# A change to a kernel

A Trainium2 kernel in raw Bass for eight cores. Each change is traced through the code before it is run; then its result is given, and at the end why.

## The reference

~~~python
import jax, jax.numpy as jnp
from jax import lax
import numpy as np
D_MODEL = 1024
BATCH = 2
SEQ = 8192
DEPTH = 1
MLA_HEADS = 8
MLA_Q_LORA = 256
MLA_KV_LORA = 128
MLA_NOPE_DIM = 64
MLA_ROPE_DIM = 32
MLA_V_DIM = 64
FOX_HEADS = 8
FOX_HEAD_DIM = 64
D_FF = 4 * D_MODEL
Q_BLOCK = 128
ROPE_THETA = 10000.0
NORM_EPS = 1e-6
MAX_POS_OFFSET = 1024
FORGET_BIAS_LO = 1.0
FORGET_BIAS_HI = 6.0
IN_SPLITS = (MLA_Q_LORA, MLA_KV_LORA, MLA_ROPE_DIM,
             FOX_HEADS * FOX_HEAD_DIM, FOX_HEADS * FOX_HEAD_DIM, FOX_HEADS * FOX_HEAD_DIM,
             FOX_HEADS, D_MODEL, D_MODEL)
D_IN = sum(IN_SPLITS)
FORGET_COL_START = sum(IN_SPLITS[:6])
kernel_name = "hybrid_mla_fox_gated_block"
def rms_norm(x, g):
    xf = x.astype(jnp.float32)
    y = xf * lax.rsqrt(jnp.mean(xf * xf, axis=-1, keepdims=True) + NORM_EPS)
    return (y * g.astype(jnp.float32)).astype(x.dtype)
def rope(x, positions):
    half = x.shape[-1] // 2
    inv_freq = ROPE_THETA ** (-jnp.arange(half, dtype=jnp.float32) / half)
    ang = positions.astype(jnp.float32)[:, None, :, None] * inv_freq
    cos, sin = jnp.cos(ang), jnp.sin(ang)
    xf = x.astype(jnp.float32)
    x1, x2 = xf[..., :half], xf[..., half:]
    out = jnp.concatenate([x1 * cos - x2 * sin, x2 * cos + x1 * sin], axis=-1)
    return out.astype(x.dtype)
def causal_block_attention(q, k, v, scale, log_f_cum=None):
    B, H, S, _ = q.shape
    dv = v.shape[-1]
    n_blocks = S // Q_BLOCK
    kf = k.astype(jnp.float32)
    vf = v.astype(jnp.float32)
    k_pos = jnp.arange(S)
    def one_block(i):
        start = i * Q_BLOCK
        qb = lax.dynamic_slice_in_dim(q, start, Q_BLOCK, axis=2).astype(jnp.float32)
        s = jnp.einsum('bhqd,bhkd->bhqk', qb, kf) * scale
        if log_f_cum is not None:
            fq = lax.dynamic_slice_in_dim(log_f_cum, start, Q_BLOCK, axis=2)
            s = s + fq[..., :, None] - log_f_cum[..., None, :]
        q_pos = start + jnp.arange(Q_BLOCK)
        mask = k_pos[None, :] <= q_pos[:, None]
        s = jnp.where(mask, s, -jnp.inf)
        p = jax.nn.softmax(s, axis=-1)
        return jnp.einsum('bhqk,bhkd->bhqd', p, vf)
    out = lax.map(one_block, jnp.arange(n_blocks))
    out = jnp.moveaxis(out, 0, 2).reshape(B, H, S, dv)
    return out.astype(v.dtype)
def split_heads(t, n_heads):
    B, S, _ = t.shape
    return t.reshape(B, S, n_heads, -1).transpose(0, 2, 1, 3)
def merge_heads(t):
    B, H, S, d = t.shape
    return t.transpose(0, 2, 1, 3).reshape(B, S, H * d)
def setup_inputs(seed: int = 0) -> dict:
    key = jax.random.key(seed)
    ks = jax.random.split(key, 20)
    L = DEPTH
    def w(k, shape, fan_in):
        return jax.random.normal(k, shape, jnp.float32) * fan_in ** -0.5
    def gain(k, shape):
        return 1.0 + 0.05 * jax.random.normal(k, shape, jnp.float32)
    x = jax.random.normal(ks[0], (BATCH, SEQ, D_MODEL), jnp.float32)
    offset = jax.random.randint(ks[1], (BATCH, 1), 0, MAX_POS_OFFSET, dtype=jnp.int32)
    positions = (offset + jnp.arange(SEQ, dtype=jnp.int32)[None, :]).astype(jnp.int32)
    b_in = 0.02 * jax.random.normal(ks[2], (L, D_IN), jnp.float32)
    forget_bias = jnp.linspace(FORGET_BIAS_LO, FORGET_BIAS_HI, FOX_HEADS, dtype=jnp.float32)
    b_in = b_in.at[:, FORGET_COL_START:FORGET_COL_START + FOX_HEADS].add(forget_bias)
    return {
        "x": x,
        "positions": positions,
        "ln_pre_mix": gain(ks[3], (L, D_MODEL)),
        "ln_post_mix": gain(ks[4], (L, D_MODEL)),
        "ln_pre_mlp": gain(ks[5], (L, D_MODEL)),
        "ln_post_mlp": gain(ks[6], (L, D_MODEL)),
        "w_in": w(ks[7], (L, D_MODEL, D_IN), D_MODEL),
        "b_in": b_in,
        "q_a_norm": gain(ks[8], (L, MLA_Q_LORA)),
        "w_uq": w(ks[9], (L, MLA_Q_LORA, MLA_HEADS * (MLA_NOPE_DIM + MLA_ROPE_DIM)), MLA_Q_LORA),
        "kv_a_norm": gain(ks[10], (L, MLA_KV_LORA)),
        "w_uk": w(ks[11], (L, MLA_KV_LORA, MLA_HEADS * MLA_NOPE_DIM), MLA_KV_LORA),
        "w_uv": w(ks[12], (L, MLA_KV_LORA, MLA_HEADS * MLA_V_DIM), MLA_KV_LORA),
        "w_o_mla": w(ks[13], (L, MLA_HEADS * MLA_V_DIM, D_MODEL), MLA_HEADS * MLA_V_DIM),
        "w_o_fox": w(ks[14], (L, FOX_HEADS * FOX_HEAD_DIM, D_MODEL), FOX_HEADS * FOX_HEAD_DIM),
        "w_out": w(ks[15], (L, D_MODEL, D_MODEL), D_MODEL),
        "w_ff1": w(ks[16], (L, D_MODEL, D_FF), D_MODEL),
        "w_ff2": w(ks[17], (L, D_FF, D_MODEL), D_FF),
    }
def reference(x, positions, ln_pre_mix, ln_post_mix, ln_pre_mlp, ln_post_mlp,
              w_in, b_in, q_a_norm, w_uq, kv_a_norm, w_uk, w_uv,
              w_o_mla, w_o_fox, w_out, w_ff1, w_ff2):
    split_idx = [int(v) for v in np.cumsum(IN_SPLITS)[:-1]]
    for l in range(DEPTH):
        h = rms_norm(x, ln_pre_mix[l])
        z = jnp.einsum('bsd,de->bse', h, w_in[l]) + b_in[l]
        (c_q, c_kv, k_r, fq, fk, fv, f_logit, ga_logit, gb_logit) = jnp.split(z, split_idx, axis=-1)
        c_q = rms_norm(c_q, q_a_norm[l])
        q_full = split_heads(jnp.einsum('bsr,re->bse', c_q, w_uq[l]), MLA_HEADS)
        q_nope, q_rot = q_full[..., :MLA_NOPE_DIM], q_full[..., MLA_NOPE_DIM:]
        q_rot = rope(q_rot, positions)
        c_kv = rms_norm(c_kv, kv_a_norm[l])
        k_nope = split_heads(jnp.einsum('bsr,re->bse', c_kv, w_uk[l]), MLA_HEADS)
        v_mla = split_heads(jnp.einsum('bsr,re->bse', c_kv, w_uv[l]), MLA_HEADS)
        k_rot = rope(k_r[:, None, :, :], positions)
        B, H, S, _ = k_nope.shape
        q_mla = jnp.concatenate([q_nope, q_rot], axis=-1)
        k_mla = jnp.concatenate([k_nope, jnp.broadcast_to(k_rot, (B, H, S, MLA_ROPE_DIM))], axis=-1)
        o_mla = causal_block_attention(q_mla, k_mla, v_mla, (MLA_NOPE_DIM + MLA_ROPE_DIM) ** -0.5)
        y_mla = jnp.einsum('bse,ed->bsd', merge_heads(o_mla), w_o_mla[l])
        q_fox = split_heads(fq, FOX_HEADS)
        k_fox = split_heads(fk, FOX_HEADS)
        v_fox = split_heads(fv, FOX_HEADS)
        log_f = jax.nn.log_sigmoid(f_logit.astype(jnp.float32))
        log_f_cum = jnp.cumsum(log_f, axis=1).transpose(0, 2, 1)
        o_fox = causal_block_attention(q_fox, k_fox, v_fox, FOX_HEAD_DIM ** -0.5, log_f_cum)
        y_fox = jnp.einsum('bse,ed->bsd', merge_heads(o_fox), w_o_fox[l])
        merged = jax.nn.sigmoid(ga_logit) * y_mla + jax.nn.sigmoid(gb_logit) * y_fox
        mix_out = jnp.einsum('bsd,de->bse', merged, w_out[l])
        x = x + rms_norm(mix_out, ln_post_mix[l])
        h2 = rms_norm(x, ln_pre_mlp[l])
        u = jnp.einsum('bsd,df->bsf', h2, w_ff1[l])
        m = jnp.einsum('bsf,fd->bsd', jnp.square(jax.nn.relu(u)), w_ff2[l])
        x = x + rms_norm(m, ln_post_mlp[l])
    return x
~~~

## The kernel

This version passes the check below. Parts that the changes do not touch are left out, as marked.

~~~python
import contextlib
import itertools
import types
import numpy as np
import ml_dtypes
import concourse.bass as bass
import concourse.mybir as mybir
from concourse.bass_utils import run_bass_kernel_spmd
F32 = mybir.dt.float32
BF16 = mybir.dt.bfloat16
I32 = mybir.dt.int32
AF = mybir.ActivationFunctionType
ALU = mybir.AluOpType
S = 8192
D = 1024
NOWN = 2048
DFF = 4096
MASKV = -3.0e5
RESCHED_SEGS = (0, 1)
EPS = 1e-6
PH_END = (0, 0.92, 0.95, 0.97)
ACT_SHARE = (0.7, 0.4, 0.2, 0.1)
PI = float(np.pi)
C_CQ, C_CKV, C_KR, C_FQ, C_FK, C_FV, C_F, C_GA, C_GB = 0, 256, 384, 416, 928, 1440, 1952, 1960, 2984
class Tok:
    __slots__ = ("writers", "readers", "gen_deps")
    def __init__(self, after=()):
        self.writers = list(after)
        self.readers = []
        self.gen_deps = list(after)
def _snap(f):
    if f.__closure__ is None:
        return f
    cells = []
    for c in f.__closure__:
        try:
            cells.append(types.CellType(c.cell_contents))
        except ValueError:
            cells.append(c)
    return types.FunctionType(f.__code__, f.__globals__, f.__name__, f.__defaults__, tuple(cells))
_DEF_N = {"pe": 512, "act": 512, "dve": 512, "pool": 1024, "sp": 512}
WINDOW = 700
LAT = 170.0
DMA_RATE = 230.0
DMA_FIX = 1900.0
class _Cap:
    def dma_start(self, out=None, in_=None, **kw):
        return max(out.nbytes(), in_.nbytes())
def _cost(eng, dma, n):
    if dma:
        return 560.0 if eng == "pool" else 320.0
    if n is None:
        n = _DEF_N[eng]
    if eng == "pe":
        return max(n, 64) / 2.4 + 3.0
    if eng == "act":
        return n / 1.2 + 100.0
    if eng == "dve":
        return n / 0.96 + 90.0
    if eng == "pool":
        return n / 0.46 + 150.0
    return 50.0
class Ins:
    __slots__ = ("eng", "fn", "idx", "deps", "sig", "signo", "dma", "dsem", "dval", "dprev", "cost", "seg", "bar", "nosig", "nb")
    def __init__(self, eng, fn, dma):
        self.eng = eng
        self.fn = fn
        self.dma = dma
        self.cost = 0.0
        self.seg = 0
        self.bar = False
        self.nosig = False
        self.nb = 0
        self.deps = []
        self.sig = False
        self.signo = 0
        self.dsem = None
        self.dval = 0
        self.dprev = None
class Prog:
    ENGS = ("pe", "act", "dve", "pool", "sp")
    NRING = 12
    def __init__(self):
        self.ins = []
        self.last = {e: None for e in self.ENGS}
        self.dmas_since_barrier = []
        self.seg = 0
    def _add(self, eng, fn, reads, writes, dma, cow=(), track=True, n=None):
        i = Ins(eng, _snap(fn), dma)
        i.idx = len(self.ins)
        i.cost = _cost(eng, dma, n)
        i.seg = self.seg
        i.nosig = not track
        deps = {}
        for t in reads:
            for w in t.writers:
                deps[w.idx] = w
        for t in writes:
            g = list(t.writers) + list(t.readers)
            for w in g:
                deps[w.idx] = w
# ... lines 102 to 117 left out
        if dma:
            i.nb = i.fn(_Cap())
# ... lines 120 to 123 left out
    def op(self, eng, fn, reads=(), writes=(), cow=(), track=True, n=None):
        return self._add(eng, fn, reads, writes, False, cow, track, n)
    def dma(self, q, fn, reads=(), writes=(), cow=()):
        return self._add(q, fn, reads, writes, True, cow)
    def reschedule(self, segs):
# ... lines 129 to 138 left out
        for k, i in enumerate(new):
            i.idx = k
    def _list_schedule(self, lst):
        bars = [i for i in lst if i.bar]
        ops = [i for i in lst if not i.bar]
        pos = {id(i): k for k, i in enumerate(ops)}
        users = [[] for _ in ops]
        indeg = [0] * len(ops)
        for k, i in enumerate(ops):
# ... lines 148 to 156 left out
        for k, i in enumerate(ops):
# ... lines 158 to 168 left out
        while remaining:
# ... lines 170 to 175 left out
            for e in stale:
# ... lines 177 to 180 left out
                for k in ready[e]:
                    if k >= lim:
                        continue
                    st = depready[k]
                    if ops[k].dma and hl > st:
                        st = hl
                    if st < ef:
                        st = ef
                    if cand is None or (st, k) < cand:
                        cand = (st, k)
# ... lines 191 to 197 left out
            st, k = pick
# ... lines 199 to 202 left out
            if i.dma:
                eng_free[e] = st + i.cost
                pipe = max(pipe, st + i.cost) + i.nb / DMA_RATE
                f = pipe + DMA_FIX
                dma_hist[e].append(f)
            else:
                f = st + i.cost
# ... lines 210 to 233 left out
        self.sim_fin = {id(i): fin[k] for k, i in enumerate(ops)}
# ... lines 235 to 321 left out
def build_program(dbg=False):
    nc = bass.Bass("TRN2", target_bir_lowering=False)
    P = Prog()
# ... lines 325 to 333 left out
    mask_h = din("maskT", [128, 64], BF16)
# ... lines 335 to 381 left out
    def bcast_rows(h, off, n):
        return bass.AP(h, off, [[0, 128], [1, n]])
    def colvec(h, off, nchunks, p=128):
        return bass.AP(h, off, [[1, p], [p, nchunks]])
    def mk_alloc(es, side="left"):
        def sb(name, shape, dt):
            return es.enter_context(nc.sbuf_tensor(name, list(shape), dt, side=side))
        return sb
    with contextlib.ExitStack() as es0:
# ... lines 391 to 395 left out
        ident = sb0("ident", [128, 128], BF16)
# ... lines 397 to 399 left out
        t_ident, t_identf, t_cst = [Tok() for _ in range(3)]
        gain_hs = [g_pre_mix_h, g_post_mix_h, g_pre_mlp_h, g_post_mlp_h]
        def load_gains(sbx, name, idxs, after=()):
            gt = sbx(name, [128, len(idxs), D], F32)
            tk = Tok(after)
            for k, gi in enumerate(idxs):
# ... lines 406 to 411 left out
        P.op("dve", lambda e: e.tensor_copy(out=ident[:], in_=identf[:]), [t_identf], [t_ident])
# ... lines 413 to 433 left out
        def normA(x_ap, x_tok, g_ap, g_tok, xn_t, ring):
            st, st_tok = new_stat()
            xk, xtok = ring.next()
            P.op("act", lambda e: e.activation(out=xn_t[:, xk, :], in_=x_ap, func=AF.Square, accum_out=st[:, 0:1]), [x_tok], [st_tok, xtok], n=1024)
            rstd_from_ss(st[:, 0:1], D, [st_tok], st[:, 2:4], st_tok)
            P.op("dve", lambda e: e.scalar_tensor_tensor(out=xn_t[:, xk, :], in0=x_ap, scalar=st[:, 2:3], in1=g_ap,
# ... lines 440 to 444 left out
        SP = [esPS.enter_context(nc.psum_tensor(f"sp{k}", [128, 1024], F32)) for k in range(2)]
# ... lines 446 to 453 left out
        y_all = y_own + [ybank(SP[k], 512 * h_, sp_toks[k][h_]) for k in range(2) for h_ in range(2)] + [ybank(OA[k], 0, oa_toks[k]) for k in range(2)]
# ... lines 455 to 457 left out
            return yb["list"][yb["i"] % len(yb["list"])]
        def normB(xn_t, xk, xtok, dst_ap, dst_tok):
            _, pb, ptok = ynext()
            for fc in range(8):
                P.op("pe", lambda e: e.transpose(out=pb[:, fc * 128:(fc + 1) * 128], in_=xn_t[:, xk, fc * 128:(fc + 1) * 128],
                                                identity=ident[:]), [xtok, t_ident], [ptok], n=128)
            evac_copy(dst_ap, pb.rearrange("p (c t) -> p c t", c=8), [ptok], [dst_tok], n=1024)
        NKV = 3
        NVV = 2
        NQ = 4
        KT = sbX("KT", [96, NKV, 2048], BF16)
        VV = sbX("VV", [128, NVV, 2080], BF16)
        QQ = sbX("QQ", [96, NQ, 512], BF16)
        k_toks = [Tok() for _ in range(NKV)]
        v_toks = [Tok() for _ in range(NVV)]
        q_toks = [Tok() for _ in range(NQ)]
        maskT = sbX("maskTs", [128, 64], BF16)
        t_mask = Tok()
        P.dma("sp", lambda e: e.dma_start(out=maskT[:], in_=mask_h.ap()), [], [t_mask])
        NPT = 4
        PT = sbX("PT", [128, NPT, 1024], BF16)
        PT_ring = Ring(NPT)
        osb = sbX("osb", [65, 2, 512], F32)
        osb_ring = Ring(2)
        def piece_groups(j, q):
            if q < j:
                banks = [[(b, 0, 512, False)] for b in range(16 * q, 16 * q + 16)]
            else:
                base = 16 * j
                banks = [[(base, 0, 512, True)]]
                for w in range(1, 8):
                    banks.append([(base + 16 - w, 512 - 32 * w, 32 * w, True), (base + w, 32 * w, 512 - 32 * w, True)])
                banks.append([(base + 8, 256, 256, True)])
            return [banks[i:i + 2] for i in range(0, len(banks), 2)]
        pieces = [(j, pr, q, a) for j in range(4) for pr in range(8) for q in range(j + 1) for a in range(2)]
        piece_no = {pc: k for k, pc in enumerate(pieces)}
        loaded = [0, 0]
        def q_slot(j, pr, a):
            return (2 * (j * 8 + pr) + a) % NQ
        def load_piece(k):
            j, pr, q, a = pieces[k]
            mixer, h = pr // 4, 2 * (pr % 4) + a
            s_ = k % NKV
            cols = slice(q * 2048, (q + 1) * 2048)
            if q == 0:
                qc = slice(j * 512, (j + 1) * 512)
                qs = q_slot(j, pr, a)
                if mixer == 0:
                    P.dma("sp", lambda e: e.dma_start(out=QQ[0:96, qs, :], in_=QTm[h, :, qc]), [t_Qm[j]], [q_toks[qs]])
                else:
                    P.dma("sp", lambda e: e.dma_start(out=QQ[0:64, qs, :], in_=QTf[h * 64:(h + 1) * 64, qc]), [t_Qf[j]], [q_toks[qs]])
                    P.dma("sp", lambda e: e.dma_start(out=QQ[64:70, qs, :], in_=bass.AP(QFX, h * NOWN + j * 512, [[8 * NOWN, 6], [1, 512]])), [t_Qx[j]], [], [q_toks[qs]])
            Km, tKm, Kx, tKx, dx = (KTm, t_Km, KR[:, cols], t_KR, 96) if mixer == 0 else (KTf, t_Kf, bass.AP(KFX, h * S + q * 2048, [[8 * S, 6], [1, 2048]]), t_Kx, 70)
            P.dma("sp", lambda e: e.dma_start(out=KT[0:64, s_, :], in_=Km[h * 64:(h + 1) * 64, cols]), [tKm[q]], [k_toks[s_]])
            P.dma("sp", lambda e: e.dma_start(out=KT[64:dx, s_, :], in_=Kx), [tKx[q]], [], [k_toks[s_]])
            if a == 0:
                vs = (k // 2) % NVV
                Vs, tV = (Vm, t_Vm) if mixer == 0 else (Vf, t_Vf)
                P.dma("sp", lambda e: e.dma_start(out=VV[:, vs, :], in_=Vs[pr % 4, :, q * 2080:(q + 1) * 2080]), [tV[q]], [v_toks[vs]])
        def loads_upto(k, lim):
            while loaded[0] <= k and loaded[0] < lim:
                load_piece(loaded[0])
                loaded[0] += 1
        LAG = 2
        infl = []
        sp_i = [-1]
        piece_lim = [0]
        def qk_exp(j, pr, q, a, grp, first, last):
            mixer = pr // 4
            dk = 96 if mixer == 0 else 70
            scale = float(96 ** -0.5) if mixer == 0 else 0.125
            qs = q_slot(j, pr, a)
            pn = piece_no[(j, pr, q, a)]
            ks = pn % NKV
            sp_i[0] += 1
            sp = sp_i[0] % 2
            st = sp_toks[sp]
            loads_upto(pn, len(pieces))
            tot = 0
            for bi, bank in enumerate(grp):
# ... lines 538 to 554 stand in the diff
            mixer, h = pr // 4, 2 * (pr % 4) + a
            u = mixer * 8 + h
            otok = oa_toks[a]
            pn = piece_no[(j, pr, q, a)]
            vs = (pn // 2) % NVV
            for bi, bank in enumerate(grp):
                off = bi * 512
                for ki, (kb, c0, N, win) in enumerate(bank):
                    st_ = first and bi == ki == 0
                    sp_ = last and bi == len(grp) - 1 and ki == len(bank) - 1
                    vo = ((kb % 16) * 2 + a) * 65
                    P.op("pe", lambda e: e.matmul(OA[a][0:65, c0:c0 + N], lhsT=VV[:, vs, vo:vo + 65], rhs=PT[:, pt_, off:off + N],
                                                  start=st_, stop=sp_), [pttok, v_toks[vs]], [otok], n=N)
                    off += N
            loads_upto(pn + NKV - 1, piece_lim[0])
            if last:
                sk, stok = osb_ring.next()
                P.op("dve", lambda e: e.tensor_copy(out=osb[:, sk, :], in_=OA[a][0:65, :]), [otok], [stok])
                P.dma("sp", lambda e: e.dma_start(out=OT[mixer, h * 64:(h + 1) * 64, j * 512:(j + 1) * 512], in_=osb[0:64, sk, :]), [stok], [], [t_OT[j]])
                P.dma("sp", lambda e: e.dma_start(out=DEN.ap()[j, u:u + 1, :], in_=osb[64:65, sk, :]), [stok], [], [t_DEN[j]])
        def x_steps(j):
            out = []
            for pr in range(8):
                for q in range(j + 1):
                    groups = piece_groups(j, q)
                    for a in range(2):
                        for gi, grp in enumerate(groups):
                            cols = sum(b[2] for bank in grp for b in bank)
                            def step(pr=pr, q=q, a=a, grp=grp, first=(q == 0 and gi == 0), last=(q == j and gi == len(groups) - 1)):
                                qk_exp(j, pr, q, a, grp, first, last)
                                if len(infl) > LAG:
                                    pv()
                            out.append((2 * cols / 2.4, step))
            return out
        def x_flush():
            while infl:
                pv()
        def merge(xs, ys, delay=0.0, end=0.97, after_y=None):
            tx, ty = sum(c for c, _ in xs), sum(c for c, _ in ys)
            i = k = 0
            dx, dy = 0.0, 0.0
            while i < len(xs) or k < len(ys):
                if k == len(ys) and after_y is not None:
                    after_y()
                    after_y = None
                fx = 2.0 if i >= len(xs) else (dx - delay * tx) / ((end - delay) * tx)
                fy = 3.0 if k >= len(ys) else dy / ty
                if fy <= fx:
                    dy += ys[k][0]
                    ys[k][1]()
                    k += 1
                else:
                    dx += xs[i][0]
                    xs[i][1]()
                    i += 1
        esY = contextlib.ExitStack()
        sbY = mk_alloc(esY)
        XS = 4
        xt = sbY("xt", [128, XS, D], F32)
        xt_ring = Ring(XS)
        xn = sbY("xn", [128, 2, D], BF16)
        xn_ring = Ring(2)
        hT = sbY("hT", [128, 2, 8, 512], BF16)
        hT_toks = [[Tok() for _ in range(4)] for _ in range(2)]
        gbcA, t_gbcA = load_gains(sbY, "gbcA", [0])
        hTo = sbY("hTo", [128, 8, 512], BF16)
        t_hTo = Tok()
        tilesA, normed = {}, {}
        def sA_load(p, t):
            r0 = p * 512
            k, tk = xt_ring.next()
            P.dma("sp", lambda e: e.dma_start(out=xt[:, k, :], in_=xb[r0 + t * 128:r0 + (t + 1) * 128, :]), [], [tk])
            tilesA[(p, t)] = (k, tk)
        def sA_normA(p, t):
            k, tk = tilesA[(p, t)]
            normed[(p, t)] = normA(xt[:, k, :], tk, gbcA[:, 0, :], t_gbcA, xn, xn_ring)
        def sA_normB(p, t):
            xk, xtok = normed[(p, t)]
            normB(xn, xk, xtok, hT[:, p % 2, :, t * 128:(t + 1) * 128], hT_toks[p % 2][t])
        def own_cols(c, t):
# ... lines 635 to 646 left out
        def wload(dst, src, tk, after=()):
# ... lines 648 to 682 left out
        for _, h_, off, C_ in col_specs:
            P.dma("act", lambda e: e.dma_start(out=rowt[r_:r_ + C_, :], in_=bass.AP(h_, off, [[128, C_], [1, 128]])), [], [], [t_rowt])
# ... lines 685 to 772 left out
        def rope_piece(dst, tok_dst, n0):
            ang, tq = eg[:, 0, 0:512], eg[:, 0, 512:1024]
            ki = qtmp[:].rearrange("p a b c -> p (a b c)").bitcast(I32)
            ta = eg_ring.toks[0]
            a3 = ang.rearrange("p (n f) -> p n f", n=16)
            posb3 = bass.AP(posf, n0, [[80, 128], [1, 16], [0, 32]])
            invb3 = bass.AP(rc, 0, [[64, 128], [0, 16], [1, 32]])
            shb3 = bass.AP(rc, 32, [[64, 128], [0, 16], [1, 32]])
# ... lines 781 to 783 left out
            P.op("dve", lambda e: e.tensor_copy(out=ki, in_=tq), [ta], [t_qtmp])
            P.op("dve", lambda e: e.tensor_copy(out=tq, in_=ki), [t_qtmp], [ta])
# ... lines 786 to 795 left out
        def chunk_slots(p):
# ... lines 797 to 809 left out
            def vproj(t):
# ... lines 811 to 813 left out
                dst = bass.AP(vst, t * 130, [[4 * 520, 128], [520, 4], [65, 2], [1, 64]])
# ... lines 815 to 875 left out
            def ckn_T():
                _, pb, ytk = ynext()
                for t in range(4):
                    P.op("pe", lambda e: e.transpose(out=pb[:, t * 128:(t + 1) * 128], in_=ckn[:, t, :], identity=ident[:]), [ckn_toks[t], t_ident], [ytk], n=128)
# ... lines 880 to 892 left out
            def krot_T():
                _, pb, ytk = ynext()
                for t in range(4):
                    P.op("pe", lambda e: e.transpose(out=pb[0:32, t * 128:(t + 1) * 128], in_=krot[:, t, :], identity=ident[:]), [t_krot, t_ident], [ytk], n=128)
# ... lines 897 to 904 left out
            def uvproj(t):
                yp, _, ytk = ynext()
                P.op("pe", lambda e: e.matmul(yp, lhsT=ckvT[:, t * 128:(t + 1) * 128], rhs=wuv[:], start=True, stop=True), [t_ckvT, t_wuv], [ytk])
                dst = bass.AP(vmst, t * 130, [[4 * 520, 128], [520, 4], [65, 2], [1, 64]])
# ... lines 909 to 917 left out
        def q_steps(k):
# ... lines 919 to 926 left out
            def cq_mm(t):
# ... lines 928 to 933 left out
                st, st_tok = new_stat()
                P.op("act", lambda e: e.activation(out=cqn[:, t, :], in_=cq[:, ck, :], func=AF.Square, accum_out=st[:, 0:1]), [ctok], [st_tok, cqn_toks[t]], n=256)
                rstd_from_ss(st[:, 0:1], 256, [st_tok], st[:, 2:4], st_tok)
                P.op("dve", lambda e: e.tensor_scalar(out=cqn[:, t, :], in0=cq[:, ck, :], scalar1=st[:, 2:3], scalar2=None, op0=ALU.mult),
                     [ctok, st_tok], [cqn_toks[t]], n=256)
            def cq_T(half):
                _, pb, ytk = ynext()
                for tt in range(2):
                    t = half * 2 + tt
                    for lc in range(2):
                        P.op("pe", lambda e: e.transpose(out=pb[:, (lc * 2 + tt) * 128:(lc * 2 + tt + 1) * 128], in_=cqn[:, t, lc * 128:(lc + 1) * 128], identity=ident[:]),
                             [cqn_toks[t], t_ident], [ytk], n=128)
# ... lines 946 to 949 left out
            def qfull(t):
# ... lines 951 to 961 left out
                sn = bass.AP(cso, n * 32, [[16 * 32, 128], [0, 8], [1, 16]])
                co = bass.AP(cso, n * 32 + 16, [[16 * 32, 128], [0, 8], [1, 16]])
# ... lines 964 to 971 left out
            def q_T(t):
                _, pb, ytk = ynext()
                for h in range(8):
                    P.op("pe", lambda e: e.transpose(out=pb[0:96, h * 128:(h + 1) * 128], in_=qb[:, t % 2, h * 96:(h + 1) * 96], identity=ident[:]),
                         [qb_toks[t % 2], t_ident], [ytk], n=128)
# ... lines 977 to 1014 left out
        def rope_pool(dst, tok_dst, n0):
            kq = eg[:, 0, 0:512].rearrange("p (n f) -> p n f", n=16)
            ta = eg_ring.toks[0]
            posb3 = bass.AP(posf, n0, [[80, 128], [1, 16], [0, 32]])
            invb3 = bass.AP(rc, 0, [[64, 128], [0, 16], [1, 32]])
            shb3 = bass.AP(rc, 32, [[64, 128], [0, 16], [1, 32]])
# ... lines 1021 to 1173 left out
        def load_ot(j, mixer, kc):
# ... lines 1175 to 1178 left out
            P.dma("sp", lambda e: e.dma_start(out=den[:, dk_, :], in_=bass.AP(DEN, j * 8192 + pr * 1024, [[8, 128], [1, 8]])), [t_DEN[j]], [dtok])
            P.op("dve", lambda e: e.reciprocal(out=den[:, dk_, :], in_=den[:, dk_, :]), [dtok], [dtok], n=60)
            P.dma("sp", lambda e: e.dma_start(out=bass.AP(RDN, j * 8192 + pr * 1024, [[8, 128], [1, 8]]), in_=den[:, dk_, :]), [dtok], [rd])
# ... lines 1182 to 1184 left out
            for hh in range(2):
                ro = j * 8192 + (pr * 2 + hh) * 512
                P.dma("sp", lambda e: e.dma_start(out=rbc[64 * hh:64 * hh + 64, bk, :], in_=bass.AP(RDN, ro, [[0, 64], [1, 512]])), [rd],
# ... lines 1188 to 1213 left out
        def W(j, t):
# ... lines 1215 to 1224 left out
            st, st_tok = new_stat()
            P.op("act", lambda e: e.activation(out=junk, in_=x1t[:, x1k, :], func=AF.Square, accum_out=st[:, 0:1]), [x1tok], [st_tok] + rl_ring.toks, n=1024)
            rstd_from_ss(st[:, 0:1], D, [st_tok], st[:, 2:4], st_tok)
            P.op("dve", lambda e: e.scalar_tensor_tensor(out=x1t[:, x1k, :], in0=x1t[:, x1k, :], scalar=st[:, 2:3], in1=gbcB[:, 0, :], op0=ALU.mult, op1=ALU.mult),
# ... lines 1229 to 1265 left out
        for k, (_, st_) in enumerate(xs3[n_p * 7:]):
# ... lines 1267 to 1274 left out
        y_ff = [ybank(SP[k], 512 * h_, sp_toks[k][h_]) for k in range(2) for h_ in range(2)]
# ... lines 1276 to 1299 left out
        with contextlib.ExitStack() as es3b:
# ... lines 1301 to 1305 left out
                    self.n = n
                    self.toks = [T3() for _ in range(n)]
                    self.i = -1
            wff2b = sb4("wff2b", [128, 16, D], BF16)
            w2_toks = wow_toks + [T3() for _ in range(16)]
            x1l = sb4("x1l", [128, 2, D], F32)
            x1l_ring = Ring3(2)
            yo = sb4("yo", [128, 2, D], F32)
            yo_ring = Ring3(2)
            junk = sb4("junk2", [128, D], BF16)
            t_junk = [T3(), T3()]
            gbcC, t_gbcC = load_gains(sb4, "gbcC", [3], aft3)
            def w2(kc):
                return wow[:, kc, :] if kc < 16 else wff2b[:, kc - 16, :]
            def load_x1(row0):
                xk, xtok = x1l_ring.next()
                P.dma("sp", lambda e: e.dma_start(out=x1l[:, xk, :], in_=X1[row0:row0 + 128, :]), [t_X1], [xtok])
                return xk, xtok
            for kc in range(32):
                P.dma("sp", lambda e: e.dma_start(out=w2(kc), in_=FF2b[:, kc * D:(kc + 1) * D]), [t_FF2b], [w2_toks[kc]])
            for j in range(4):
                if j:
                    for oc in range(32):
                        FF1(oc, "pool" if oc % 2 else "dve")
                if j + 1 < 4:
                    load_h2(j + 1)
                nxt_x = load_x1(j * 512)
                for t in range(4):
                    row0 = j * 512 + t * 128
                    xk, xtok = nxt_x
                    if t + 1 < 4:
                        nxt_x = load_x1(row0 + 128)
                    pks = []
                    for hf in range(2):
                        yp, _, ytk = ynext()
                        for kc in range(32):
                            P.op("pe", lambda e: e.matmul(yp, lhsT=aT[:, kc, t * 128:(t + 1) * 128], rhs=w2(kc)[:, hf * 512:(hf + 1) * 512],
                                                          start=(kc == 0), stop=(kc == 31)), [aT_toks[kc], w2_toks[kc]], [ytk])
                        pks.append((yp, ytk))
                    st, st_tok = new_stat()
                    for hf in range(2):
                        yp, ytk = pks[hf]
                        P.op("act", lambda e: e.activation(out=junk[:, hf * 512:(hf + 1) * 512], in_=yp, func=AF.Square, accum_out=st[:, hf:hf + 1]),
                             [ytk], ([st_tok, t_junk[hf]] if hf == 0 else [t_junk[hf]]), ([] if hf == 0 else [st_tok]))
                    P.op("dve", lambda e: e.tensor_tensor(out=st[:, 0:1], in0=st[:, 0:1], in1=st[:, 1:2], op=ALU.add), [st_tok], [st_tok], n=1)
                    rstd_from_ss(st[:, 0:1], D, [st_tok], st[:, 2:4], st_tok)
                    yk, ytok = yo_ring.next()
                    for hf in range(2):
                        yp, ytk = pks[hf]
                        P.op("dve", lambda e: e.scalar_tensor_tensor(out=yo[:, yk, hf * 512:(hf + 1) * 512], in0=yp, scalar=st[:, 2:3],
                                                                    in1=gbcC[:, 0, hf * 512:(hf + 1) * 512], op0=ALU.mult, op1=ALU.mult),
                             [ytk, st_tok, t_gbcC], ([ytok] if hf == 0 else []), ([] if hf == 0 else [ytok]))
                    P.op("pool", lambda e: e.tensor_tensor(out=yo[:, yk, :], in0=yo[:, yk, :], in1=x1l[:, xk, :], op=ALU.add), [ytok, xtok], [ytok])
                    P.dma("sp", lambda e: e.dma_start(out=outp[row0:row0 + 128, :], in_=yo[:, yk, :]), [ytok], [], [t_out])
            P.op("sp", lambda e: None, [t_out], [], track=False)
            P.reschedule(RESCHED_SEGS)
            run_engine = P.emit(sems)
            with nc.Block() as block:
                @block.sync
                def _(e):
                    run_engine("sp", e)
                @block.tensor
                def _(e):
                    run_engine("pe", e)
                @block.scalar
                def _(e):
                    run_engine("act", e)
                @block.vector
                def _(e):
                    run_engine("dve", e)
                @block.gpsimd
                def _(e):
                    run_engine("pool", e)
        esM.close()
        esR.close()
        esPS.close()
    return nc
def _perm(g):
    own = 32 * g + np.arange(32)
    return np.concatenate([own, np.setdiff1d(np.arange(128), own)])
# ... lines 1386 to 1392 stand in the diff
    ropec = np.ascontiguousarray(np.broadcast_to(rc[None, :], (128, 64))).astype(np.float32)
    tri = np.ascontiguousarray((pm[:, None] <= pm[None, :]).astype(np.float32))
    return maskT, ropec, tri
_NC_CACHE = {}
def kernel(x, positions, ln_pre_mix, ln_post_mix, ln_pre_mlp, ln_post_mlp, w_in, b_in, q_a_norm, w_uq,
           kv_a_norm, w_uk, w_uv, w_o_mla, w_o_fox, w_out, w_ff1, w_ff2, _dbg=False):
    x = np.asarray(x, np.float32)
    positions = np.asarray(positions, np.int32)
    if _dbg not in _NC_CACHE:
        _NC_CACHE[_dbg] = build_program(dbg=_dbg)
    nc = _NC_CACHE[_dbg]
    f32 = lambda a: np.ascontiguousarray(np.asarray(a, np.float32))
    w = f32(w_in[0])
    def kp(a, K):
        return np.ascontiguousarray(a.reshape(K, 128, a.shape[1]).transpose(1, 0, 2).reshape(128, -1))
    def kpm(a, K):
        n = a.shape[1] // 128
        return np.ascontiguousarray(a.reshape(K, 128, n, 128).transpose(2, 1, 0, 3).reshape(n, 128, K * 128))
    wc = np.concatenate([w[:, C_CKV:C_CKV + 160], w[:, C_F:C_F + 8]], axis=1)
    shared = {
        "w_c": kp(wc, 8), "w_fk": kpm(w[:, C_FK:C_FK + 512], 8), "w_fv": kp(w[:, C_FV:C_FV + 512], 8),
        "w_fq": kpm(w[:, C_FQ:C_FQ + 512], 8), "w_cq": kp(w[:, C_CQ:C_CQ + 256], 8),
        "w_g": kpm(w[:, C_GA:C_GA + 2048], 8).reshape(2048, 1024), "b_in": f32(b_in[0]),
        "ln_pre_mix": f32(ln_pre_mix[0]), "ln_post_mix": f32(ln_post_mix[0]),
        "ln_pre_mlp": f32(ln_pre_mlp[0]), "ln_post_mlp": f32(ln_post_mlp[0]),
        "q_a_norm": f32(q_a_norm[0]), "kv_a_norm": f32(kv_a_norm[0]),
        "w_uq": kp(f32(w_uq[0]), 2), "w_uk": f32(w_uk[0]), "w_uv": f32(w_uv[0]),
        "w_o_mla": kp(f32(w_o_mla[0]), 4), "w_o_fox": kp(f32(w_o_fox[0]), 4), "w_out": kp(f32(w_out[0]), 8),
        "w_ff1": kp(f32(w_ff1[0]), 8), "w_ff2": kp(f32(w_ff2[0]), 32),
    }
    in_maps = []
    own_idx = []
    for c in range(8):
        b, g = c // 4, c % 4
        idx = (128 * np.arange(64)[:, None] + 32 * g + np.arange(32)[None, :]).reshape(-1)
        own_idx.append((b, idx))
        maskT, ropec, tri = _host_consts(g)
        m = dict(shared)
        pm = _perm(g)
        m["xb"] = np.ascontiguousarray(x[b].reshape(64, 128, D)[:, pm].reshape(S, D))
        m["xo"] = np.ascontiguousarray(x[b][idx])
        m["posb"] = np.ascontiguousarray(positions[b].reshape(64, 128)[:, pm].T)
        m["poso"] = np.ascontiguousarray(positions[b][idx].reshape(16, 128).T)
        m["triP"] = tri
        m["maskT"] = maskT
        m["ropec"] = ropec
        in_maps.append(m)
    res = run_bass_kernel_spmd(nc, in_maps, core_ids=list(range(8)))
    out = np.empty((2, S, D), np.float32)
    for c in range(8):
        b, idx = own_idx[c]
        out[b, idx] = np.asarray(res.results[c]["out"], np.float32)
    if _dbg:
        return out, res.results
    return out
~~~

## The check

Each version is built for the chip and then run in the instruction-level simulator with its race detector on. The run must end, and the outputs must be finite and agree with the reference within bounds. A version can fail by a data race, a semaphore race, a deadlock, NaN or inf, wrong values, a read of memory that it has not written, or a refusal by the build. The simulator fills memory that was never written with NaN and refuses most reads of bytes that still belong to an earlier tile.

## Change 1, to the kernel above

~~~diff
--- before.py
+++ after.py
@@ -538,17 +538,18 @@
                 off = 0
                 for ki, (kb, c0, N, win) in enumerate(bank):
                     P.op("pe", lambda e: e.matmul(SP[sp][:, bi * 512 + off:bi * 512 + off + N], lhsT=KT[0:dk, ks, (kb % 16) * 128:(kb % 16 + 1) * 128],
-                                                  rhs=QQ[0:dk, qs, c0:c0 + N], start=(ki == 0), stop=(not win)),
+                                                  rhs=QQ[0:dk, qs, c0:c0 + N], start=(ki == 0), stop=(ki == len(bank) - 1)),
                          [k_toks[ks], q_toks[qs]], ([st[bi]] if ki == 0 else []), ([] if ki == 0 else [st[bi]]), n=N)
                     off += N
-                if bank[0][3]:
-                    nb = len(bank)
-                    mo = bass.AP(SP[sp], bi * 512, [[1024, 128], [bank[0][2], nb], [1, 32]])
-                    P.op("pe", lambda e: e.matmul(mo, lhsT=ident[:], rhs=maskT[:, 0:32 * nb].rearrange("p (a b) -> p a b", a=nb),
-                                                  start=False, stop=True), [t_ident, t_mask], [], [st[bi]], n=64)
                 tot += off
             pt_, pttok = PT_ring.next()
             P.op("act", lambda e: e.activation(out=PT[:, pt_, 0:tot], in_=SP[sp][:, 0:tot], func=AF.Exp, scale=scale), st[0:len(grp)], [pttok], n=tot)
+            for bi, bank in enumerate(grp):
+                if bank[0][3]:
+                    nb = len(bank)
+                    mo = bass.AP(PT, pt_ * 1024 + bi * 512, [[NPT * 1024, 128], [bank[0][2], nb], [1, 32]])
+                    P.op("dve", lambda e: e.tensor_tensor(out=mo, in0=mo, in1=maskT[:, 0:32 * nb].rearrange("p (a b) -> p a b", a=nb), op=ALU.min),
+                         [pttok, t_mask], [pttok], n=64)
             infl.append((j, pr, q, a, grp, pt_, pttok, first, last))
         def pv():
             j, pr, q, a, grp, pt_, pttok, first, last = infl.pop(0)
@@ -1386,7 +1387,7 @@
 def _host_consts(g):
     q = 32 * g + np.arange(32)
     pm = _perm(g)
-    m = np.where(pm[:, None] <= q[None, :], 0.0, MASKV).astype(np.float32)
+    m = np.where(pm[:, None] <= q[None, :], np.inf, 0.0).astype(np.float32)
     maskT = np.ascontiguousarray(np.concatenate([m, m], axis=1)).astype(ml_dtypes.bfloat16)
     invf = (10000.0 ** (-np.arange(16, dtype=np.float32) / 16.0)).astype(np.float32)
     rc = np.concatenate([invf, invf, np.zeros(16, np.float32), np.full(16, np.pi / 2, np.float32)])
~~~

### Trace

1. Hunks in order.
 - Score matmuls into `SP[sp]`: `stop` becomes `ki == len(bank) - 1`.
 - The PE mask matmul (`ident` × `maskT`, added in PSUM) is removed.
 - After `Exp`, one DVE `min` per diagonal bank works in place on `PT` slot `pt_`, reading `maskT`, with tokens `pttok` and `t_mask`.
 - Host: mask values change from 0 / `MASKV` to inf / 0.

2. Flags. At j=0, q=0 the first group has bank 0 = [(0,0,512)] and bank 1 = [(15,480,32),(1,32,480)]. Bank 0 gets start and stop on its one matmul. Bank 1 gets start=True, stop=False on 32 columns, then start=False, stop=True on columns 32..511. Does the second matmul add to stale data? The Trainium skill's PSUM page says a first_mm matmul clears the bits of the whole 2 KiB bank, and a matmul without it overwrites where they are clear. The columns are disjoint, so it overwrites. Full banks with q<j have one entry, start and stop both true. Every group ends in a stop.

3. Does `Exp` still follow all the matmuls? It reads `st[0:len(grp)]`. The ki=0 matmul is in writes and the ki=1 matmul in the cow list of `st[bi]`, the list the removed mask matmul also used. The removed matmul carried only its `t_ident` and `t_mask` dependencies; the second of these moves to the DVE op.

4. Geometry. `PT` is [128, 4, 1024], row 4096 = `NPT * 1024`. The copy is `PT[:, pt_, 0:tot]` from `SP[sp][:, 0:tot]`, so bank bi sits at bi*512. At w=1, offset 512 of the slot, step 32, count 2: columns 512..543 and 544..575, the first 32 queries of blocks 15 and 1. At w=4: step 128, blocks (12,384,128) and (4,128,384), windows at 0 and 128 of that bank. At w=7: step 224, blocks (9,288,224) and (7,224,288). The last bank (8,256,256) is alone, tot=256, nb=1, window 0..31. For bank 0 nb=1, window 0..31. Each window is the diagonal block: query column c0 = 32 times the key-block index within the piece. Slot 3, bank 1, w=7 reaches 3*1024+512+224+31 = 3839 < 4096. All bytes touched were written by this group's `Exp`.

5. Do later queries need masking outside the window? Columns beyond the first 32 belong to later 128-row blocks, wholly visible. The mask rows follow `pm` and its columns `q`; the host still duplicates m, giving 64 columns for nb=2.

6. Ordering. `Exp` writes `pttok`; DVE op 0 reads and writes it, so depends on `Exp`. DVE op 1 depends on op 0. `pv()` later reads `pttok` with the DVE op as writer, so PV follows the mask. On slot reuse four groups later `Exp` writes `pttok` against its writers and readers, PV included. Dependencies point only to earlier ops, and LAG=2 with 4 slots never requires a future op. The dependency merging at lines 102 to 117 is left out. No cycle arises.

7. Closures: the lambda uses `mo`, `nb` and `maskT`; `_snap` copies the cells at `_add`, so the bi loop does not alias them.

8. Legality: `tensor_tensor` min, both inputs bf16 SBUF from partition 0, output identical to in0. Same start quadrant, so the VectorE page's hang condition is not met. GpSimd is not involved, nor does DVE touch PSUM.

9. Does unmasked `Exp` overflow? Masked fox scores hold fq − fk with k>q, which is positive: up to 127 terms of −log sigmoid. With bias 1 and logit spread about 1 the mean term is near 0.41, total about 52, spread about 4. Even 62 plus a q·k/8 of about 5 gives exp(67) ≈ 1e29, below 3e38 in fp32 and bf16. Other heads have larger biases and smaller sums; MLA has no decay. All values stay finite.

10. Does min produce the right value? Allowed: min(p, inf) = p. Forbidden: min(p, 0) = 0, since p ≥ 0. There is no inf × 0 product, unlike a multiplicative mask. The denominator comes from the same `PT` through row 64 of OA, so it agrees.

11. The inf itself enters by the DMA of `maskT` and is read by DVE; no output of an arithmetic op carries it. The printed lines show no finite test on operands, leaving some risk.

12. Forecast: no certain fault was found. The riskiest new access is the in-place DVE write to `PT` between `Exp` and PV, closed by `[pttok, t_mask], [pttok]`; the residual doubt is the inf constant. The version is expected to pass.

Verdict before the run: it passes the check (chance of passing: 77 in 100).

### Result

The version produced NaN or inf.

~~~text
NonfiniteError: maskT has 1056 nonfinite elements, 12.890625%
~~~

## Trying a fix

The message counts 1056 nonfinite elements in the input `maskT`, 12.890625% of 128 × 64 = 8192. For g=0, `pm` begins with rows 0 to 31 and `q` is 0 to 31, so `pm[:, None] <= q[None, :]` holds 32 × 33 / 2 = 528 times; `np.concatenate([m, m], axis=1)` doubles that to 1056. The changed `np.where(..., np.inf, 0.0)` puts inf in every allowed entry, so the host input itself is refused. Step 11 left this only as a risk. A repair that keeps the `min` has to supply a finite upper bound that bf16 holds and no needed probability reaches. The host constant is the one place: the DVE `min` can stay as written. No other printed constant is infinite.

~~~diff
--- before.py
+++ after.py
@@ -1388,5 +1388,5 @@
     q = 32 * g + np.arange(32)
     pm = _perm(g)
-    m = np.where(pm[:, None] <= q[None, :], np.inf, 0.0).astype(np.float32)
+    m = np.where(pm[:, None] <= q[None, :], 3.0e38, 0.0).astype(np.float32)
     maskT = np.ascontiguousarray(np.concatenate([m, m], axis=1)).astype(ml_dtypes.bfloat16)
     invf = (10000.0 ** (-np.arange(16, dtype=np.float32) / 16.0)).astype(np.float32)
~~~

3.0e38 stays finite in float32 and after rounding to bf16, whose largest value is about 3.39e38. Allowed probabilities lie far below it, so `min` returns them unchanged, and forbidden ones still become 0. Shapes, tokens and counts stay the same. The remaining risk is a fault hidden by the early refusal: an overflow of the unmasked fox `Exp`, which step 9 puts near 1e29, or an ordering fault through the left-out dependency lines. Both look unlikely. Chance of passing: 88 in 100.

The patched version passed the check.

The run confirms that a finite bound in `maskT` passes the check, though the patched version was not run on a chip. The patch removes what the message reported: no inf is left in the mask, while `min` works as before and the change stays whole. It changes only a host constant and repairs no computed value: by ordinary arithmetic `min` gives the same result with inf as with 3.0e38 for every finite probability up to that bound. "No other printed constant is infinite" holds for the kernel only; the reference prints `-jnp.inf`. A 1/0 mask with a multiply in place of `ALU.min` would also be finite.

## Why change 1 failed

The check lists "NaN or inf" as a failure of its own, beside asking for finite outputs, so an operand such as `maskT` has to be finite even where the arithmetic would absorb an inf. Before the change the mask held finite 0.0 and `MASKV`, added in PSUM. A chip would likely not be harmed: by ordinary arithmetic min(p, inf) is p, though no chip run shows it.

The trace in hindsight. Step 11 went wrong. It noted "The inf itself enters by the DMA of `maskT`" and then set weight on "no output of an arithmetic op carries it", as if mainly computed results were tested. The printed `np.inf` beside the check's wording was reason enough before the run to rate the risk much higher. Step 12 named the inf constant as a residual doubt but kept a pass as the forecast, though the constant is present on every schedule and every core.

Step 10 is sound as arithmetic, but min(p, inf) = p answers a different question from whether inf may be present. The geometry of step 4 recounts correctly: nine diagonal banks, the last alone, and a top column of 3839 below 4096. Steps 2, 5 and 8 hold against the printed lines, and the patched version keeps the same matmul flags and the same in-place `min`. Steps 3 and 6 rest partly on the left-out dependency lines, and the pass agrees with them. Step 9's bound is an estimate, and the pass agrees with it for these inputs. No second fault showed.

To carry over. When a change introduces `np.inf` as a mask constant in a kernel input, hold the stored operand itself against the check's finiteness rule, besides working out whether the arithmetic neutralises it.
